# A change to a kernel

A Trainium2 kernel in Tile. Each change is traced through the code before it is run; then its result is given, and at the end why.

## The inputs

From the reference program:

~~~python
D_MODEL = 1024
BATCH = 1
SEQ = 512
DEPTH = 1
N_META = 16
HGRN_HEADS = 8
HGRN_EXPAND = 128
HGRN_FDIM = HGRN_HEADS * HGRN_EXPAND
HGRN_VDIM = D_MODEL
HGRN_HEAD_V = HGRN_VDIM // HGRN_HEADS
CONV_DIM = D_MODEL
CONV_WIDTH = 3
D_FF = 2816
FFN_CONV_WIDTH = 3
CHUNK = 64
EPS = 1e-6
IN_SIZES = (HGRN_FDIM,
            HGRN_FDIM,
            HGRN_VDIM,
            HGRN_VDIM,
            CONV_DIM,
            CONV_DIM,
            CONV_DIM,
            D_MODEL,
            D_MODEL)
IN_TOTAL = sum(IN_SIZES)
kernel_name = "hgrn2_shortconv_gated_hybrid"
_drawn_inputs = setup_inputs
def setup_inputs(seed: int = 0) -> dict:
    key = jax.random.key(seed)
    ks = jax.random.split(key, 16)
    f32 = jnp.float32
    nrm = lambda k, shape, s: jax.random.normal(k, shape, f32) * s
    return {
        "x": nrm(ks[0], (BATCH, SEQ, D_MODEL), 1.0),
        "meta_tokens": nrm(ks[1], (N_META, D_MODEL), 1.0),
        "lb_param": nrm(ks[2], (DEPTH + 1, HGRN_FDIM), 0.1),
        "attn_norm_w": 1.0 + nrm(ks[3], (DEPTH, D_MODEL), 0.02),
        "w_in": nrm(ks[4], (DEPTH, D_MODEL, IN_TOTAL), D_MODEL ** -0.5),
        "hgrn_norm_w": 1.0 + nrm(ks[5], (DEPTH, HGRN_HEAD_V), 0.02),
        "conv_w": nrm(ks[6], (DEPTH, CONV_WIDTH, CONV_DIM), CONV_WIDTH ** -0.5),
        "w_out": nrm(ks[7], (DEPTH, D_MODEL, D_MODEL), D_MODEL ** -0.5),
        "ffn_norm_w": 1.0 + nrm(ks[8], (DEPTH, D_MODEL), 0.02),
        "w_up": nrm(ks[9], (DEPTH, D_MODEL, 2 * D_FF), D_MODEL ** -0.5),
        "ffn_conv_w": nrm(ks[10], (DEPTH, FFN_CONV_WIDTH, D_FF), FFN_CONV_WIDTH ** -0.5),
        "ffn_conv_b": nrm(ks[11], (DEPTH, D_FF), 0.02),
        "w_down": nrm(ks[12], (DEPTH, D_FF, D_MODEL), D_FF ** -0.5),
        "final_norm_w": 1.0 + nrm(ks[13], (D_MODEL,), 0.02),
    }
def setup_inputs(seed=0):
    import zlib
    import numpy as np
    out = dict(_drawn_inputs(seed))
    spreads = {}
    factors = {'lb_param': 8.0,
     'attn_norm_w': 2.991,
     'hgrn_norm_w': 31.369,
     'ffn_norm_w': 15.833,
     'ffn_conv_b': 21.591,
     'final_norm_w': 7.51}
    for name, (base, spread) in spreads.items():
        noise = np.random.default_rng([zlib.crc32(name.encode()), seed]).standard_normal(out[name].shape)
        drawn = base * np.exp(spread * noise) if base else spread * noise
        out[name] = __import__('jax').numpy.asarray(drawn.astype(out[name].dtype))
    for name, factor in factors.items():
        out[name] = (out[name] * factor).astype(out[name].dtype)
    return out
~~~

## The kernel

This version passes the check below. Parts that the changes do not touch are left out, as marked.

~~~python
from contextlib import ExitStack
import concourse.bass as bass
import concourse.tile as tile
from concourse import mybir
from concourse._compat import with_exitstack
F32 = mybir.dt.float32
F32R = mybir.dt.float32r
I32 = mybir.dt.int32
AF = mybir.ActivationFunctionType
ALU = mybir.AluOpType
PSUM = bass.MemoryType.PSUM
P = 128
D = 1024
KT = D // P
NMETA = 16
SEQ = 512
L = NMETA + SEQ
T0 = 14
LT = L - T0
TC = 12
LC = L - TC
DFF = 2816
NF = DFF // P
EPS = 1e-6
NCH = SEQ // P
QW = 192
WARM = 40
# ... lines 28 to 40 stand in the diff
               ("lb0", 8), ("lb1", 8)):
    PAR[_n] = (_o, _w)
    _o += _w
NPAR = _o
@with_exitstack
def block_kernel(ctx: ExitStack, tc: tile.TileContext, xT, par, wts, pairs, ident, masks, finw, out):
# ... lines 47 to 60 stand in the diff
        next_unit[0] += 1
        raw = wpool.tile([P, KT, P], F32, name=f"wr{u}", tag="wr")
        n = KT // parts
        return raw, [lambda i=i: nc.sync.dma_start(raw[:, i:i + n, :], wts[u, :, i:i + n, :])
                     for i in range(0, KT, n)]
    def split_unit(raw, parts=1):
        h = whl.tile([P, KT, P], F32R, name="wh", tag="wh")
        lo = whl.tile([P, KT, P], F32R, name="wl", tag="wl")
        n = KT // parts
        def part(i):
            act.copy(h[:, i:i + n, :], raw[:, i:i + n, :])
            dve.tensor_tensor(lo[:, i:i + n, :], raw[:, i:i + n, :], h[:, i:i + n, :].bitcast(F32),
                              op=ALU.subtract)
        return h, lo, [lambda i=i: part(i) for i in range(0, KT, n)]
    def load_unit():
        raw, loads = fetch()
        h, lo, parts = split_unit(raw)
        loads[0]()
        parts[0]()
        return h, lo
    def mm3(ps, wh, wl, rh, rl, spans, first, last):
        at = 512 - (spans[0][1] - spans[0][0]) if len(spans) > 1 else 0
        outs = []
        for a, b in spans:
            outs.append((ps[:, at:at + b - a], a, b))
            at += b - a
        for o, a, b in outs:
            pe.matmul(o, wh, rh[:, a:b], start=first, stop=False)
            pe.matmul(o, wh, rl[:, a:b], start=False, stop=False)
        for o, a, b in outs:
            pe.matmul(o, wl, rh[:, a:b], start=False, stop=last)
    def res(ps, spans):
        n0 = spans[0][1] - spans[0][0]
        at = 512 - n0 if len(spans) > 1 else 0
        return ps[:, at:at + spans[-1][1] - spans[0][0]]
    pending = []
    beat = [0, 5]
    def tick():
        beat[0] += 1
# ... lines 100 to 106 stand in the diff
        turn[0] += 1
        return pool.tile([P, 1024], F32, name="psm", tag="psm")
    def mtile(rh, rl, spans, unit=None):
        h, lo = unit or load_unit()
        ps = new_ps()
        for k in range(KT):
            mm3(ps, h[:, k, :], lo[:, k, :], rh[k], rl[k], spans, k == 0, k == KT - 1)
            tick()
        return ps
    FULL = ((0, L // 2), (L // 2, L))
    PART = ((T0, T0 + 256), (T0 + 256, L))
    CONV = ((TC, TC + LC // 2), (TC + LC // 2, L))
    LATE = ((0, 256), (256, LT))
    def split(dst_h, dst_l, src):
        act.copy(dst_h, src)
        dve.tensor_tensor(dst_l, src, dst_h.bitcast(F32), op=ALU.subtract)
    def split_scaled(dst_h, dst_l, src, w):
        act.activation(dst_h, src, AF.Copy, scale=w)
        dve.scalar_tensor_tensor(dst_l, src, w, dst_h.bitcast(F32), op0=ALU.mult, op1=ALU.subtract)
    def evac(ps, spans, dst, r):
        dve.tensor_tensor(dst, res(ps, spans), r, op=ALU.mult)
# ... lines 128 to 145 left out
        dve.scalar_tensor_tensor(dst, t, 1.5, y, op0=ALU.add, op1=ALU.mult)
    def spread_rstd(dst, acc, bank, pool, n):
# ... lines 148 to 155 left out
        for c, o in enumerate(offs):
            dg = pool.tile([P, P], F32, name="dg", tag="dg", bufs=2)
            if c % 2:
                act.activation(dg, id_t, AF.Copy, scale=r[:, c:c + 1])
# ... lines 160 to 162 left out
                pe.matmul(bank(0)[:, o:o + P], ones, dg, start=True, stop=True)
            else:
                pe.matmul(bank(1)[:, 16:16 + n - SEQ], ones, dg[:, P - n + SEQ:], start=True, stop=True)
# ... lines 166 to 172 stand in the diff
    def load_x(k):
        nc.sync.dma_start(xt[k], xT[k * P:(k + 1) * P, :])
    nc.sync.dma_start(par_t, par)
    heads[0][1][0]()
    load_x(0)
    heads[1][1][0]()
    load_x(1)
    for i in range(1, 4):
        heads[0][1][i]()
        heads[1][1][i]()
# ... lines 183 to 194 left out
    def pr(name, i=0, n=1):
        o, _ = PAR[name]
        return par_t[:, o + i:o + i + n]
    onesD = const.tile([P, P], F32, name="onesD")
    one1 = const.tile([P, 1], F32, name="one1")
# ... lines 200 to 213 left out
    lb = const.tile([P, KT], F32, name="lb")
    lbc = const.tile([P, KT], F32, name="lbc")
    dve.tensor_tensor(lbm, pr("lb0", 0, 8), pr("lb1", 0, 8), op=ALU.max)
    dve.tensor_tensor(lbe0, pr("lb0", 0, 8), lbm, op=ALU.subtract)
    dve.tensor_tensor(lbe1, pr("lb1", 0, 8), lbm, op=ALU.subtract)
    act.activation(lbe0, lbe0, AF.Exp)
    act.activation(lbe1, lbe1, AF.Exp)
    dve.tensor_tensor(lbe1, lbe0, lbe1, op=ALU.add)
# ... lines 222 to 304 stand in the diff
        Vt = p2.tile([P, NCH, P], F32, name="Vt", tag="Vt")
        act.copy(Vt, psv)
        pm = pmisc.tile([P, 512], F32, name="pm", tag="pm")
        pe.transpose(pm[:M1, :P], V[:, :M1], id_t)
        Vm = p2.tile([M1, P], F32, name="Vm", tag="Vm")
        act.copy(Vm, pm[:M1, :P])
        yield
        G = Gs[0]
        nc.gpsimd.tensor_copy(G[:, :, :14], F[:, 1:15].unsqueeze(1).to_broadcast([P, 2, 14]))
        nc.gpsimd.tensor_copy(G[:, 1, 14:15], F[:, 15:16])
# ... lines 315 to 372 left out
        ps = pqk.tile([P, NCH, P], F32, name="psq", tag="psq")
# ... lines 374 to 422 left out
        rs = p2.tile([P, NCH + 1], F32, name="rs", tag="rs")
        rsqrt(rs, ss, P, p2, NCH + 1, "o")
        on = p2.tile([P, NCH, P], F32, name="on", tag="on", bufs=1)
        dve.tensor_tensor(on, po, rs[:, :NCH].unsqueeze(2).to_broadcast([P, NCH, P]), op=ALU.mult)
        dve.tensor_scalar(om, om, rs[:2, NCH:], None, op0=ALU.mult)
        yield
        ps = pqk.tile([P, NCH, P], F32, name="psq", tag="psq")
        for c in range(NCH):
            pe.transpose(ps[:, c, :], on[:, c, :], id_t)
        pms = pmisc.tile([P, 512], F32, name="pm", tag="pm")
# ... lines 433 to 509 stand in the diff
        fa[i] = fp2.tile([P, LT], F32, name="fa", tag="fa")
        return lambda: evac(ps, LATE, fa[i], rstd2)
    def early_val(i, unit):
        ps = mtile(vh, vl, MAIN1, unit)
        val[i] = fp2.tile([P, SEQ], F32, name="fv", tag="fv")
        return lambda: dve.tensor_tensor(val[i], ps[:, :SEQ], rstd2[:, 2:], op=ALU.mult)
    def gate(i):
        a = fa[i]
        g = fp2.tile([P, SEQ], F32, name="fg", tag="fg")
        act.activation(g, a[:, 2:], AF.Identity, bias=pr("fb", i), scale=pr("fconv", 3 * i + 2))
        for d in (1, 2):
            dve.scalar_tensor_tensor(g, a[:, 2 - d:LT - d], pr("fconv", 3 * i + 2 - d), g,
                                     op0=ALU.mult, op1=ALU.add)
        act.activation(g, g, AF.Silu)
        dve.tensor_tensor(g, g, val[i], op=ALU.mult)
        split(*gs[i], g)
    with tc.tile_pool(name="rp1", bufs=1) as rp:
        acc = fp2.tile([P, LT], F32, name="acc", tag="fa")
        for k in range(KT):
            ps = mtile(mh, ml, LATE)
            hk = xt[k][:, T0:]
            dve.tensor_tensor(hk, res(ps, LATE), hk, op=ALU.add)
            split_scaled(vh[k], vl[k], hk, pr("ffn", k))
            add_square(acc, hk, rp, LT, k)
        first = early_a(0, load_unit())
        ahead = load_unit()
# ... lines 536 to 629 stand in the diff
    for q, (f, i) in enumerate(units):
        unit = ahead
# ... lines 632 to 642 stand in the diff
    HT = [[xt[4 * q + c][:, :512] for q in range(2)] for c in range(NCH)]
    for q in range(2):
        ts = [new_ps(), new_ps()]
        for c in range(NCH):
            bank = ts[c // 2][:, c % 2 * 512:c % 2 * 512 + 512]
            for i in range(4):
# ... lines 649 to 700 stand in the diff
        nonlocal n
        if n % 2 == 0:
            wcur[:] = [w.rearrange("p k n -> p (k n)") for w in load_unit()]
# ... lines 704 to 706 left out
    def down3(o, g, c, w, first, last):
        gh, gl = (x[:, c * P:(c + 1) * P] for x in gs[g])
        wh, wl = w
        pe.matmul(o, gh, wh, start=first, stop=False)
        pe.matmul(o, gh, wl, start=False, stop=False)
        pe.matmul(o, gl, wh, start=False, stop=last)
    def down_part(grp):
        for q in range(2):
            ts = [new_ps(), new_ps()]
            banks = [ts[c // 2][:, c % 2 * 512:c % 2 * 512 + 512] for c in range(NCH)]
            for g in grp:
                w = down_block()
                for c in range(NCH):
                    down3(banks[c], g, c, w, g == grp[0], g == grp[-1])
                if g != grp[-1]:
                    yield
            for c in range(NCH):
                dve.tensor_tensor(HT[c][q], banks[c], HT[c][q], op=ALU.add)
            yield
    work = iter(())
    def more():
# ... lines 728 to 748 stand in the diff
    ss = tp.tile([P, NCH, 2], F32, name="ssf")
    junk = tp.tile([P, 512], F32, name="junkf")
    grp = spans[-1]
    ws = [[down_block() for _ in grp] for q in range(2)]
    for c in range(NCH):
        ps = new_ps()
        for q in range(2):
            o = ps[:, q * 512:(q + 1) * 512]
            for g, w in zip(grp, ws[q]):
# ... lines 758 to 772 left out
def _masks():
# ... lines 774 to 776 left out
    for lev, m in enumerate((1, 4, 16)):
        at = 0
# ... lines 779 to 784 left out
def kernel(**inputs):
    import numpy as np
    import concourse.bacc as bacc
    from concourse.bass_utils import run_bass_kernel_spmd
    a = {k: np.asarray(v) for k, v in inputs.items()}
    xT = np.ascontiguousarray(np.concatenate([a["meta_tokens"], a["x"][0]], axis=0).T)
    def cols(v, n):
        return v.reshape(n, P).T
    def taps(w, n):
        return w.reshape(3, n, P).transpose(2, 1, 0).reshape(P, 3 * n)
    par = np.ascontiguousarray(np.concatenate([
        cols(a["attn_norm_w"][0], 8), cols(a["hgrn_norm_w"][0], 1), taps(a["conv_w"][0], 8),
# ... lines 797 to 819 stand in the diff
        args.append(nc.dram_tensor(f"in_{name}", v.shape, mybir.dt.from_np(v.dtype),
                                   kind="ExternalInput").ap())
    args.append(nc.dram_tensor("out_0", (SEQ, D), F32, kind="ExternalOutput").ap())
# ... lines 823 to 826 left out
~~~

## The check

Each version is built for the chip and then run in the instruction-level simulator with its race detector on. The run must end, and the outputs must be finite and agree with the reference within bounds. A version can fail by a data race, a semaphore race, a deadlock, NaN or inf, wrong values, a read of memory that it has not written, or a refusal by the build. The simulator fills memory that was never written with NaN and refuses most reads of bytes that still belong to an earlier tile. Tile gives a tile its slot at its first write; tiles of one tag take their slots in the order in which the code first writes them, while other ready work may be reordered; a deadlock over slots is found when the kernel is built.

## Change 1, to the kernel above

~~~diff
--- before.py
+++ after.py
@@ -28,13 +28,12 @@
 GROUPS = (6, 6, 6, 4)
 G0 = EARLY = GROUPS[0]
 COLS = {"q": 0, "f": 1, "i": 2, "g": 3, "b": 4, "c": 5, "x": 6, "ga": 7, "gb": 8}
-def unit_order():
-    out = [(n, 0) for n in ("f", "q", "i")]
-    for j in range(KT):
-        if j + 1 < KT:
-            out += [(n, j + 1) for n in ("f", "q", "i")]
-        out += [(n, j) for n in ("b", "c", "x", "g", "ga", "gb")]
-    return out
+FIRST = [("f", 0), ("q", 0), ("i", 0), ("c", 0), ("x", 0), ("b", 0), ("gb", 0)]
+SINGLE = [("i", 1)] + [u for j in range(1, KT) for u in ([("i", j + 1)] if j + 1 < KT else []) + [("b", j), ("gb", j)]]
+PAIRS = [("f", "q", 1), ("g", "ga", 0)]
+for _j in range(1, KT):
+    PAIRS += ([("f", "q", _j + 1)] if _j + 1 < KT else []) + [("c", "x", _j), ("g", "ga", _j)]
+HL = L // 2
 PAR = {}
 _o = 0
 for _n, _w in (("attn", 8), ("hg", 1), ("conv", 24), ("ffn", 8), ("fconv", 66), ("fb", 22),
@@ -47,14 +46,18 @@
     nc = tc.nc
     dve, act, pe = nc.vector, nc.scalar, nc.tensor
     const = ctx.enter_context(tc.tile_pool(name="const", bufs=1))
-    xpool = ctx.enter_context(tc.tile_pool(name="xpool", bufs=1))
+    big = ctx.enter_context(tc.tile_pool(name="big", bufs=1))
     wpool = ctx.enter_context(tc.tile_pool(name="wpool", bufs=3))
     whl = ctx.enter_context(tc.tile_pool(name="whl", bufs=4))
-    pmain = ctx.enter_context(tc.tile_pool(name="pmain", bufs=2, space=PSUM))
     scan = ExitStack()
+    ppair = scan.enter_context(tc.tile_pool(name="ppair", bufs=1, space=PSUM))
     pqk = scan.enter_context(tc.tile_pool(name="pqk", bufs=2, space=PSUM))
     po_pool = scan.enter_context(tc.tile_pool(name="po", bufs=1, space=PSUM))
     pmisc = scan.enter_context(tc.tile_pool(name="pmisc", bufs=1, space=PSUM))
+    def home(i, dtype=F32, n=528, name="t"):
+        return big.tile([P, 528], dtype, name=f"{name}{i}", tag=f"b{i}")[:, :n]
+    def pbank(i):
+        return ppair.tile([P, 512], F32, name="pr", tag=f"pr{i}", bufs=1 + (i == 0))
     next_unit = [0]
     def fetch(parts=1):
         u = next_unit[0]
@@ -100,7 +103,7 @@
         if pending and beat[0] > 0 and beat[0] % beat[1] == 0:
             if next(pending[0], "end") == "end":
                 pending.pop(0)
-    mains = [pmain]
+    mains = []
     turn = [0]
     def new_ps():
         pool = mains[turn[0] // 2 % len(mains)]
@@ -166,7 +169,7 @@
         act.copy(dst[:, :SEQ], bank(0)[:, :SEQ])
         act.copy(dst[:, SEQ:], bank(1)[:, 16:16 + n - SEQ])
     par_t = const.tile([P, NPAR], F32, name="par_t")
-    xt = [xpool.tile([P, L], F32, name=f"xt{k}", tag=f"xt{k}") for k in range(KT)]
+    xt = [home(k, name="xt") for k in range(KT)]
     id_t = const.tile([P, P], F32, name="id_t")
     mk_t = const.tile([P, 3, QW], I32, name="mk_t")
     heads = [fetch(4) for _ in range(2)]
@@ -222,83 +225,184 @@
     dve.reciprocal(lbe1, lbe1)
     dve.tensor_tensor(lb, lbe0, lbe1, op=ALU.mult)
     dve.tensor_scalar(lbc, lb, -1.0, 1.0, op0=ALU.mult, op1=ALU.add)
-    mg_pool = ctx.enter_context(tc.tile_pool(name="mg", bufs=1, side="right"))
-    mh = [mg_pool.tile([P, 516], F32R, name=f"mh{k}", tag=f"mh{k}")[:, :LT] for k in range(KT)]
-    ml = [mg_pool.tile([P, 516], F32R, name=f"ml{k}", tag=f"ml{k}")[:, :LT] for k in range(KT)]
+    hp = ctx.enter_context(tc.tile_pool(name="hp", bufs=1, side="right"))
+    next_pair = [0]
+    def pair_weights():
+        w = pairs[next_pair[0]]
+        next_pair[0] += 1
+        x = wpool.tile([P, KT, P], F32, name="wr", tag="wr")
+        nc.sync.dma_start(x, w[:, 0:2].rearrange("p a (j n) -> p (a j) n", n=P))
+        t = hp.tile([P, 4 * L], F32, name="wt", tag="wt", bufs=2)[:, :4 * 512].rearrange("p (a n) -> p a n", a=4)
+        nc.sync.dma_start(t[:, 1:3, :], w[:, 1:3])
+        nc.sync.dma_start(t[:, 0, :], w[:, 2])
+        nc.sync.dma_start(t[:, 3, :], w[:, 3])
+        out = {}
+        def halves(src, names):
+            n = 4 * len(names)
+            t = "" if n == KT else "s"
+            h = whl.tile([P, n, P], F32R, name="wh", tag="wh" + t, bufs=4 if n == KT else 1)
+            lo = whl.tile([P, n, P], F32R, name="wl", tag="wl" + t, bufs=4 if n == KT else 1)
+            act.copy(h, src)
+            dve.tensor_tensor(lo, src, h.bitcast(F32), op=ALU.subtract)
+            for q, nm in enumerate(names):
+                out[nm] = (h[:, 4 * q:4 * q + 4], lo[:, 4 * q:4 * q + 4])
+        def blocks(a, b):
+            return t[:, a:b, :].rearrange("p a (j n) -> p (a j) n", n=P)
+        halves(x, ("M12", "M11"))
+        xf = x.rearrange("p (a j) n -> p a (j n)", a=2)
+        for q in (1, 2):
+            dve.tensor_tensor(t[:, q, :], t[:, q, :], t[:, 3, :], op=ALU.add)
+        dve.tensor_tensor(t[:, 3, :], t[:, 2, :], xf[:, 1, :], op=ALU.add)
+        halves(blocks(2, 4), ("S1", "S2"))
+        s4f = hp.tile([P, L], F32, name="s4", tag="ct", bufs=2)[:, :512]
+        s4 = s4f.rearrange("p (j n) -> p j n", j=4)
+        dve.tensor_tensor(s4f, t[:, 3, :], xf[:, 0, :], op=ALU.add)
+        halves(blocks(0, 2), ("M22", "S3"))
+        halves(s4, ("S4",))
+        return out
+    def product(ps, w, c, start):
+        h, lo = w
+        for j in range(4):
+            ch, cl = cmb[c, j // 2]
+            ch, cl = ch[:, j % 2], cl[:, j % 2]
+            pe.matmul(ps, h[:, j], ch, start=start and j == 0, stop=False, skip_group_check=True)
+            pe.matmul(ps, h[:, j], cl, start=False, stop=False, skip_group_check=True)
+            pe.matmul(ps, lo[:, j], ch, start=False, stop=j == 3, skip_group_check=True)
+            if j % 2:
+                tick()
+    def keep(r, n, w):
+        c = hp.tile([P, HL], F32, name=n, tag="c1" if n == "c3" else n)[:, :w]
+        act.copy(c, r)
+        return c
+    class Pair:
+        def __init__(self, w, sink, width, fill):
+            self.w, self.sink, self.width, self.fill = w, sink, width, fill
+            self.r1, self.r2, self.r3 = (pbank(q)[:, :width] for q in range(3))
+            product(self.r1, w["M11"], "U11", True)
+        def middle(self):
+            w, r1, r2, r3, n = self.w, self.r1, self.r2, self.r3, self.width
+            c1 = keep(r1, "c1", n)
+            product(r2, w["M12"], "U21", True)
+            self.sink.n1a(r2, c1)
+            product(r1, w["S2"], "D6", False)
+            self.c2 = keep(r1, "c2", n)
+            product(r3, w["S1"], "D5", True)
+            self.fill()
+            product(r1, w["S3"], "D7", False)
+            self.sink.n2b(r3, keep(r1, "c3", n))
+            self.fill()
+        def last(self):
+            product(self.r1, self.w["M22"], "D4", False)
+            self.sink.n2a(self.r1)
+            product(self.r3, self.w["S4"], "U22", False)
+            self.sink.n1b(self.r3, self.c2)
+    cmb = {}
+    def plain(c, src, jp, n):
+        for t, hl in zip(cmb[c, jp], "hl"):
+            if hl == "h":
+                act.copy(t, src)
+            else:
+                dve.tensor_tensor(t, src, cmb[c, jp][0].bitcast(F32), op=ALU.subtract)
+    def combos(hn, jp, n, total, lone):
+        A, B = slice(0, n), slice(total - n, total)
+        u11, u12 = hn[0][:, :, A], hn[0][:, :, B]
+        u21, u22 = hn[1][:, :, A], hn[1][:, :, B]
+        for c, u in [("U11", u11), ("U21", u21), ("U22", u22)] + ([("U12", u12)] if lone else []):
+            plain(c, u, jp, n)
+            yield
+        def piece():
+            return hp.tile([P, L], F32, name="ct", tag="ct", bufs=2)[:, :2 * n].rearrange("p (j n) -> p j n", j=2)
+        d5 = piece()
+        dve.tensor_tensor(d5, u11, u12, op=ALU.subtract)
+        plain("D5", d5, jp, n)
+        yield
+        d6 = piece()
+        dve.scalar_tensor_tensor(d6, d5, -1.0, u22, op0=ALU.mult, op1=ALU.subtract)
+        plain("D6", d6, jp, n)
+        yield
+        d4 = piece()
+        dve.scalar_tensor_tensor(d4, d6, -1.0, u21, op0=ALU.mult, op1=ALU.subtract)
+        plain("D4", d4, jp, n)
+        yield
+        d7 = piece()
+        dve.tensor_tensor(d7, u22, u12, op=ALU.subtract)
+        plain("D7", d7, jp, n)
+        yield
+    def normed(src, name, r, n, jp):
+        t = hp.tile([P, 4 * L], F32, name="hn", tag="wt", bufs=2)
+        hn = [t[:, h * 2 * n:(h + 1) * 2 * n].rearrange("p (j n) -> p j n", j=2) for h in range(2)]
+        for j in range(2):
+            for h in range(2):
+                k = 4 * h + 2 * jp + j
+                dve.scalar_tensor_tensor(hn[h][:, j, :], src(k), pr(name, k), r, op0=ALU.mult, op1=ALU.mult)
+        return hn
     ph = ExitStack()
     p1 = ph.enter_context(tc.tile_pool(name="ph1", bufs=1))
-    z0 = [p1.tile([P, L], F32, name=f"z0{i}") for i in range(2)]
-    uh = [p1.tile([P, L], F32R, name=f"uh{k}", tag=f"uh{k}") for k in range(KT)]
-    ul = [p1.tile([P, L], F32R, name=f"ul{k}", tag=f"ul{k}") for k in range(KT)]
+    uh = [home(8 + k, F32R, name="uh") for k in range(KT)]
+    ul = [home(16 + k, F32R, name="ul") for k in range(KT)]
     rstd = p1.tile([P, L], F32, name="rstd")
     Ks = [p1.tile([P, L + 1], F32, name=f"K{i}") for i in range(2)]
-    Vs = [p1.tile([P, L + 1], F32, name=f"V{i}") for i in range(2)]
+    V_t = p1.tile([P, L + 1], F32, name="V")
     Fs = [p1.tile([P, L + 1], F32, name=f"F{i}") for i in range(2)]
     As = [p1.tile([P, NCH, P], F32, name=f"A{i}") for i in range(2)]
-    Qs = [p1.tile([P, LT], F32, name=f"Q{i}") for i in range(2)]
-    cx = p1.tile([P, LC], F32, name="cx")
+    Qs = [p1.tile([P, L], F32, name=f"Q{i}") for i in range(2)]
+    nc.gpsimd.memset(V_t[:, L:], 0.0)
     for i in range(2):
         nc.gpsimd.memset(Ks[i][:, L:], 0.0)
-        nc.gpsimd.memset(Vs[i][:, L:], 0.0)
         nc.gpsimd.memset(Fs[i][:, L:], 1.0)
         nc.gpsimd.memset(As[i], 0.0)
+    HALF = (slice(0, HL), slice(HL, L))
+    def raw3(o, wh, wl, rh, rl, first, last):
+        pe.matmul(o, wh, rh, start=first, stop=False)
+        pe.matmul(o, wh, rl, start=False, stop=False)
+        pe.matmul(o, wl, rh, start=False, stop=last)
+    def raw_unit(unit, sink):
+        h, lo = unit
+        for i, at in enumerate(HALF):
+            o = pbank(1 - i)[:, :HL]
+            for k in range(KT):
+                raw3(o, h[:, k, :], lo[:, k, :], uh[k][:, at], ul[k][:, at], k == 0, k == KT - 1)
+                if k % 2:
+                    tick()
+            sink(o, at)
+    def half_unit(unit, i, sink):
+        h, lo = unit
+        o = pbank(1 - i)[:, :HL]
+        for k in range(KT):
+            rh, rl = cmb[(("U11", "U12"), ("U21", "U22"))[k // 4][i], k % 4 // 2]
+            raw3(o, h[:, k, :], lo[:, k, :], rh[:, k % 2], rl[:, k % 2], k == 0, k == KT - 1)
+            if k % 2:
+                tick()
+        sink(o, HALF[i])
     with tc.tile_pool(name="rp0", bufs=1) as rp:
         acc = rp.tile([P, L], F32, name="acc")
-        firsts = [(split_unit(raw, 4), new_ps()) for raw, _ in heads]
-        sides = ((FULL, L, z0[0]), (PART, LT, z0[1][:, :LT]))
+        firsts = [(split_unit(raw, 4), [pbank(i) for i in q]) for (raw, _), q in zip(heads, ((1, 2), (0, 0)))]
         for k in range(KT):
             if k % 2 == 0:
                 firsts[0][0][2][k // 2]()
             split_scaled(uh[k], ul[k], xt[k], pr("attn", k))
             if k % 2 == 0:
                 firsts[1][0][2][k // 2]()
-            for ((h, lo, _), ps), (spans, _, _) in zip(firsts, sides):
-                mm3(ps, h[:, k, :], lo[:, k, :], uh[k], ul[k], spans, k == 0, k == KT - 1)
+            for (h, lo, _), banks in firsts:
+                for o, at in zip(banks, HALF):
+                    raw3(o[:, :HL], h[:, k, :], lo[:, k, :], uh[k][:, at], ul[k][:, at], k == 0, k == KT - 1)
             if k == 5:
                 h3rd, l3rd, parts = split_unit(third[0])
                 parts[0]()
         for k in range(KT):
             add_square(acc, xt[k], rp, L, k)
-        for (_, ps), (spans, _, z) in zip(firsts, sides):
-            act.copy(z, res(ps, spans))
+        for (_, banks), dst in zip(firsts, (Fs[0], Qs[0])):
+            for o, at in zip(banks, HALF):
+                act.copy(dst[:, at], o[:, :HL])
+        ahead = [load_unit()]
         banks = [pqk.tile([P, NCH * P], F32, name="psq", tag="psq") for _ in range(2)]
         spread_rstd(rstd, acc, lambda i: banks[i], rp, L)
-        act.copy(Vs[0][:, :L], res(mtile(uh, ul, FULL, (h3rd, l3rd)), FULL))
+        raw_unit((h3rd, l3rd), lambda o, at: act.copy(V_t[:, at], o))
     p2 = ph.enter_context(tc.tile_pool(name="ph2", bufs=2))
-    def sig(src, n):
-        s = p2.tile([P, n], F32, name="sg", tag="sg")
-        act.activation(s, src, AF.Sigmoid)
-        return s
-    def fqi(j):
-        b = j % 2
-        if j:
-            ps = mtile(uh, ul, FULL)
-            z = p2.tile([P, L], F32, name="z", tag="z")
-            evac(ps, FULL, z, rstd)
-        else:
-            z = z0[0]
-            dve.tensor_tensor(z, z, rstd, op=ALU.mult)
-        s = sig(z, L)
-        dve.tensor_scalar(Fs[b][:, :L], s, lbc[:, j:j + 1], lb[:, j:j + 1], op0=ALU.mult, op1=ALU.add)
-        act.activation(Ks[b][:, :L], Fs[b][:, :L], AF.Identity, bias=one1, scale=-1.0)
-        if j:
-            ps = mtile(uh, ul, PART)
-            z = p2.tile([P, L], F32, name="z", tag="z")[:, :LT]
-            evac(ps, PART, z, rstd[:, T0:])
-        else:
-            z = z0[1][:, :LT]
-            dve.tensor_tensor(z, z, rstd[:, T0:], op=ALU.mult)
-        s = sig(z, LT)
-        dve.tensor_tensor(Qs[b], z, s, op=ALU.mult)
-        if j:
-            ps = mtile(uh, ul, FULL)
-            evac(ps, FULL, Vs[b][:, :L], rstd)
-        else:
-            dve.tensor_tensor(Vs[b][:, :L], Vs[b][:, :L], rstd, op=ALU.mult)
     M1 = NMETA + 1
     def recur(j, oS):
         b = j % 2
-        K, V, F, Q, A = Ks[b], Vs[b], Fs[b], Qs[b], As[b]
+        K, V, F, Q, A = Ks[b], V_t, Fs[b], Qs[b][:, T0:], As[b]
         psv = pqk.tile([P, NCH, P], F32, name="psq", tag="psq")
         for c in range(NCH):
             pe.transpose(psv[:, c, :], V[:, M1 + c * P:M1 + (c + 1) * P], id_t)
@@ -433,77 +537,217 @@
         pe.transpose(pms[:, :2], om, id_t[:2, :2])
         act.activation(oS[:, 2:], ps.rearrange("p a b -> p (a b)"), AF.Copy, scale=pr("hg"))
         act.activation(oS[:, :2], pms[:, :2], AF.Copy, scale=pr("hg"))
-    def mix(j, oS):
-        r = rstd[:, T0:]
-        ps = mtile(uh, ul, PART)
-        yb = p2.tile([P, LT], F32, name="yb", tag="yb")
-        evac(ps, PART, yb, r)
-        rc = rstd[:, TC:]
-        ps = mtile(uh, ul, CONV)
-        evac(ps, CONV, cx, rc)
-        ps = mtile(uh, ul, CONV)
-        z = p2.tile([P, L], F32, name="z", tag="z")[:, :LC]
-        evac(ps, CONV, z, rc)
-        dve.tensor_tensor(cx, cx, z, op=ALU.mult)
+    def ring(tag="z", bufs=3):
+        return p2.tile([P, L], F32, name=tag, tag=tag, bufs=bufs)
+    def decay(j):
+        b = j % 2
+        F, K = Fs[b][:, :L], Ks[b][:, :L]
+        act.activation(F, F, AF.Sigmoid)
+        act.activation(F, F, AF.Identity, scale=lbc[:, j:j + 1], bias=lb[:, j:j + 1])
+        act.activation(K, F, AF.Identity, bias=one1, scale=-1.0)
+    def minus(dst, r3, c3):
+        dve.scalar_tensor_tensor(dst, r3, -1.0, c3, op0=ALU.mult, op1=ALU.subtract)
+    lo_, hi_ = HALF
+    class FQ:
+        def __init__(self, j):
+            self.j, self.F, self.Q, self.s = j, Fs[j % 2], Qs[j % 2], ring()
+        def n1a(self, r2, c1):
+            dve.tensor_tensor(self.F[:, lo_], r2, c1, op=ALU.add)
+        def n2b(self, r3, c3):
+            minus(self.Q[:, hi_], r3, c3)
+            act.activation(self.s[:, hi_], self.Q[:, hi_], AF.Sigmoid)
+            dve.tensor_tensor(self.Q[:, hi_], self.Q[:, hi_], self.s[:, hi_], op=ALU.mult)
+        def n2a(self, r1):
+            act.activation(self.s[:, lo_], r1, AF.Sigmoid, scale=-1.0)
+            dve.scalar_tensor_tensor(self.Q[:, lo_], r1, -1.0, self.s[:, lo_], op0=ALU.mult, op1=ALU.mult)
+        def n1b(self, r3, c2):
+            dve.tensor_tensor(self.F[:, hi_], r3, c2, op=ALU.add)
+            decay(self.j)
+    def conv(j, cx):
         acc = p2.tile([P, LT], F32, name="cacc", tag="cacc", bufs=1)
-        dve.tensor_scalar(acc, cx[:, 2:], pr("conv", 3 * j + 2), None, op0=ALU.mult)
+        act.activation(acc, cx[:, T0:], AF.Copy, scale=pr("conv", 3 * j + 2))
         for d in (1, 2):
-            dve.scalar_tensor_tensor(acc, cx[:, 2 - d:LC - d], pr("conv", 3 * j + 2 - d), acc,
+            dve.scalar_tensor_tensor(acc, cx[:, T0 - d:L - d], pr("conv", 3 * j + 2 - d), acc,
                                      op0=ALU.mult, op1=ALU.add)
-        dve.tensor_tensor(yb, yb, acc, op=ALU.mult)
-        ps = mtile(uh, ul, PART)
-        z = p2.tile([P, L], F32, name="z", tag="z")[:, :LT]
-        evac(ps, PART, z, r)
-        s = sig(z, LT)
-        ga = p2.tile([P, LT], F32, name="gacc", tag="gacc")
-        dve.tensor_tensor(ga, z, s, op=ALU.mult)
-        ps = mtile(uh, ul, PART)
-        z = p2.tile([P, L], F32, name="z", tag="z")[:, :LT]
-        evac(ps, PART, z, r)
-        s = sig(z, LT)
-        dve.tensor_tensor(ga, ga, s, op=ALU.mult)
-        ps = mtile(uh, ul, PART)
+        return acc
+    class CX:
+        def __init__(self, j):
+            self.j, self.cx, self.x = j, ring("cx", 1), ring()
+        def n1a(self, r2, c1):
+            dve.tensor_tensor(self.cx[:, lo_], r2, c1, op=ALU.add)
+        def n2b(self, r3, c3):
+            minus(self.x[:, hi_], r3, c3)
+        def n2a(self, r1):
+            dve.scalar_tensor_tensor(self.cx[:, lo_], r1, -1.0, self.cx[:, lo_], op0=ALU.mult, op1=ALU.mult)
+        def n1b(self, r3, c2):
+            dve.tensor_tensor(self.cx[:, hi_], r3, c2, op=ALU.add)
+            dve.tensor_tensor(self.cx[:, hi_], self.cx[:, hi_], self.x[:, hi_], op=ALU.mult)
+            y[self.j] = conv(self.j, self.cx)
+    class GA:
+        def __init__(self, j):
+            self.j, self.g, self.a = j, ring("zg", 1), ring("za", 1)
+        def n1a(self, r2, c1):
+            dve.tensor_tensor(self.g[:, lo_], r2, c1, op=ALU.add)
+        def n2b(self, r3, c3):
+            minus(self.a[:, hi_], r3, c3)
+            act.activation(self.a[:, hi_], self.a[:, hi_], AF.Sigmoid)
+        def n2a(self, r1):
+            act.activation(self.a[:, lo_], r1, AF.Sigmoid, scale=-1.0)
+        def n1b(self, r3, c2):
+            g = self.g
+            dve.tensor_tensor(g[:, hi_], r3, c2, op=ALU.add)
+            s = ring()
+            act.activation(s[:, T0:], g[:, T0:], AF.Sigmoid)
+            dve.tensor_tensor(g[:, T0:], g[:, T0:], s[:, T0:], op=ALU.mult)
+            dve.tensor_tensor(g[:, T0:], g[:, T0:], self.a[:, T0:], op=ALU.mult)
+            ga[self.j] = g
+    def parts(at):
+        a = max(at.start, T0)
+        return slice(a - at.start, HL), slice(a - T0, at.stop - T0)
+    def b_gate(j):
+        def sink(o, at):
+            i, t = parts(at)
+            dve.tensor_tensor(y[j][:, t], y[j][:, t], o[:, i], op=ALU.mult)
+        return sink
+    def b_merge(j):
+        s = ring()
+        def sink(o, at):
+            i, t = parts(at)
+            act.activation(s[:, t], o[:, i], AF.Sigmoid)
+            dve.tensor_tensor(y[j][:, t], y[j][:, t], s[:, t], op=ALU.mult)
+        return sink
+    def value(j):
+        return lambda o, at: act.copy(V_t[:, at], o)
+    y, ga, merged = {}, {}, {}
+    oS = {}
+    def begin(j):
+        oS[j] = p2.tile([P, LT], F32, name="oS", tag="oS", bufs=1)
+        pending.append(recur(j, oS[j]))
+    def merge(j):
         while pending:
             if next(pending[0], "end") == "end":
                 pending.pop(0)
-        z = p2.tile([P, L], F32, name="z", tag="z")[:, :LT]
-        evac(ps, PART, z, r)
-        s = sig(z, LT)
-        dve.tensor_tensor(yb, yb, s, op=ALU.mult)
-        dve.tensor_tensor(ga, ga, oS, op=ALU.mult)
-        dve.tensor_tensor(ga, ga, yb, op=ALU.add)
-        split(mh[j], ml[j], ga)
-    fqi(0)
-    for j in range(KT):
-        oS = p2.tile([P, LT], F32, name="oS", tag="oS")
-        beat[:] = ([-10, 6] if j == 0 else [0, 7] if j + 1 < KT else [0, 5])
-        pending.append(recur(j, oS))
+        g = ga[j]
+        merged[j] = home(8 + j, n=LT, name="mg")
+        dve.tensor_tensor(g[:, T0:], g[:, T0:], oS[j], op=ALU.mult)
+        dve.tensor_tensor(merged[j], g[:, T0:], y[j], op=ALU.add)
+    def times(dst):
+        def sink(o, at):
+            dve.tensor_tensor(dst[:, at], o, rstd[:, at], op=ALU.mult)
+        return sink
+    names = ["U11", "U21", "U22", "U12"]
+    for q, c in enumerate(["U12", "U11", "U21", "U22"]):
+        for jp in range(2):
+            cmb[c, jp] = [home(24 + 4 * q + 2 * jp + h, F32R, name="cm").rearrange("p (j n) -> p j n", j=2)
+                          for h in range(2)]
+    def prepare():
+        hns = []
+        for jp in range(2):
+            hns.append(normed(lambda k: xt[k], "attn", rstd, L, jp))
+            yield
+        works = [combos(hns[jp], jp, HL, L, True) for jp in range(2)]
+        for _ in range(4):
+            for w in works:
+                next(w)
+            yield
+        for jp, w in enumerate(works):
+            for q, c in enumerate(["D5", "D6", "D4", "D7"]):
+                cmb[c, jp] = [home((0, 16)[jp] + 2 * q + h, F32R, name="cm").rearrange("p (j n) -> p j n", j=2)
+                              for h in range(2)]
+            yield from w
+    work = [prepare()]
+    def some(n):
+        for _ in range(n):
+            next(work[0], None)
+    for dst in (Fs[0], Qs[0], V_t):
+        dve.tensor_tensor(dst[:, :L], dst[:, :L], rstd, op=ALU.mult)
+    decay(0)
+    s = ring()
+    act.activation(s, Qs[0], AF.Sigmoid)
+    dve.tensor_tensor(Qs[0], Qs[0], s, op=ALU.mult)
+    cx0, x0 = ring("cx", 1), ring()
+    def x_sink(o, at):
+        times(x0)(o, at)
+        dve.tensor_tensor(cx0[:, at], cx0[:, at], x0[:, at], op=ALU.mult)
+        if at is hi_:
+            y[0] = conv(0, cx0)
+    def b0_sink(o, at):
+        z = ring()
+        times(z)(o, at)
+        i, t = parts(at)
+        dve.tensor_tensor(y[0][:, t], y[0][:, t], z[:, at][:, i], op=ALU.mult)
+    def gb0_sink(o, at):
+        z = ring()
+        times(z)(o, at)
+        act.activation(z[:, at], z[:, at], AF.Sigmoid)
+        i, t = parts(at)
+        dve.tensor_tensor(y[0][:, t], y[0][:, t], z[:, at][:, i], op=ALU.mult)
+    for q, sink in enumerate((times(cx0), x_sink, b0_sink, gb0_sink)):
+        unit = ahead.pop()
+        ahead.append(load_unit())
+        some(1)
+        raw_unit(unit, sink)
+        some(1)
+        if q == 0:
+            beat[:] = [-4, 6]
+            begin(0)
+    items = [("s", value(1)), ("p", lambda: FQ(1)), ("p", lambda: GA(0)), ("m", 0)]
+    for j in range(1, KT):
         if j + 1 < KT:
-            fqi(j + 1)
-        mix(j, oS)
+            items += [("p", lambda j=j: FQ(j + 1)), ("s", value(j + 1))]
+        items += [("p", lambda j=j: CX(j)), ("p", lambda j=j: GA(j)), ("s", b_gate(j)),
+                  ("s", lambda j=j: b_merge(j)), ("m", j)]
+    cur = None
+    for q, (kind, arg) in enumerate(items):
+        if kind == "m":
+            if cur:
+                cur.last()
+                cur = None
+            merge(arg)
+            if arg + 1 < KT:
+                beat[:] = [0, 6 if arg + 2 < KT else 4]
+                begin(arg + 1)
+        elif kind == "p":
+            w = pair_weights()
+            nxt = Pair(w, arg(), HL, lambda: None)
+            if cur:
+                cur.last()
+            cur = nxt
+            cur.middle()
+        else:
+            unit = ahead.pop() if ahead else load_unit()
+            sink = arg() if arg.__name__ == "<lambda>" and arg.__code__.co_argcount == 1 else arg
+            half_unit(unit, 0, sink)
+            if cur:
+                cur.last()
+                cur = None
+            some(99)
+            half_unit(unit, 1, sink)
+    some(99)
     ph.close()
     scan.close()
+    pmain = ctx.enter_context(tc.tile_pool(name="pmain", bufs=2, space=PSUM))
+    mains.append(pmain)
     pairs_ps = ExitStack()
     mains.append(pairs_ps.enter_context(tc.tile_pool(name="pmain1", bufs=2, space=PSUM)))
     HW = 258
     fp1 = ctx.enter_context(tc.tile_pool(name="fp1", bufs=1))
     fp2 = ctx.enter_context(tc.tile_pool(name="fp2", bufs=2))
     rstd2 = fp1.tile([P, LT], F32, name="rstd2")
-    ch, cl = {}, {}
-    homes = [(mg_pool, f"m{s}{k}") for s in "hl" for k in range(KT)]
-    homes += [(fp1, f"cb{i}") for i in range(12)]
+    gp0 = ctx.enter_context(tc.tile_pool(name="gp0", bufs=1))
     fa, val, gs = {}, {}, {}
-    gp0 = ctx.enter_context(tc.tile_pool(name="gp0", bufs=1))
-    slots = []
-    def more_slots(pool, n):
-        for _ in range(n):
-            i = len(slots)
-            slots.append((pool.tile([P, SEQ], F32R, name=f"gh{i}"), pool.tile([P, SEQ], F32R, name=f"gl{i}")))
-    more_slots(gp0, G0)
-    up = ExitStack()
-    vpool = up.enter_context(tc.tile_pool(name="vpool", bufs=1))
-    vh = [vpool.tile([P, LT], F32R, name=f"vh{k}", tag=f"vh{k}") for k in range(KT)]
-    vl = [vpool.tile([P, LT], F32R, name=f"vl{k}", tag=f"vl{k}") for k in range(KT)]
+    slots = [(gp0.tile([P, SEQ], F32R, name=f"gh{i}"), gp0.tile([P, SEQ], F32R, name=f"gl{i}")) for i in range(4)]
+    xt = [home(k, name="xr") for k in range(KT)]
+    for k in range(KT):
+        load_x(k)
+    mh, ml = [], []
+    for k in range(KT):
+        mh.append(home(24 + k, F32R, LT, "mh"))
+        ml.append(home(32 + k, F32R, LT, "ml"))
+        split(mh[k], ml[k], merged[k])
+    vt = [*range(16, 24), *range(8, 16)]
+    vh = [home(i, F32R, LT, "vh") for i in vt[:8]]
+    vl = [home(i, F32R, LT, "vl") for i in vt[8:]]
     MAIN1 = ((2, 2 + SEQ),)
     def early_a(i, unit):
         ps = mtile(vh, vl, LATE, unit)
@@ -536,94 +780,17 @@
         ps = new_ps()
         spread_rstd(rstd2, acc, lambda i: ps[:, 512 * i:512 * i + 512], rp, LT)
         first()
-    for c in (4, 0, 5, 1, 3, 6, 2):
-        for t in (ch, cl):
-            for jp in range(2):
-                pool, tag = homes.pop()
-                t[c, jp] = pool.tile([P, 2, HW], F32R, name=f"cmb{len(homes)}", tag=tag)
-    hp = ctx.enter_context(tc.tile_pool(name="hp", bufs=1, side="right"))
-    hn = {}
-    A, B = slice(0, HW), slice(LT - HW, LT)
-    def norm(h, j):
-        k = 4 * h + j
-        if j % 2 == 0:
-            if h == 0:
-                hn["t"] = hp.tile([P, 4 * LT], F32, name="hn", tag="wt", bufs=2)
-            hn[h, j // 2] = hn["t"][:, h * 2 * LT:(h + 1) * 2 * LT].rearrange("p (j n) -> p j n", j=2)
-        dve.scalar_tensor_tensor(hn[h, j // 2][:, j % 2, :], xt[k][:, T0:], pr("ffn", k), rstd2,
-                                 op0=ALU.mult, op1=ALU.mult)
-    def plain(c, src, sign, jp):
-        act.activation(ch[c, jp], src, AF.Copy, scale=sign)
-        if sign > 0:
-            dve.tensor_tensor(cl[c, jp], src, ch[c, jp].bitcast(F32), op=ALU.subtract)
-        else:
-            dve.scalar_tensor_tensor(cl[c, jp], src, -1.0, ch[c, jp].bitcast(F32),
-                                     op0=ALU.mult, op1=ALU.subtract)
-    def combos(jp):
-        u11, u12 = hn[0, jp][:, :, A], hn[0, jp][:, :, B]
-        u21, u22 = hn[1, jp][:, :, A], hn[1, jp][:, :, B]
-        def both(c, x, y):
-            t = hp.tile([P, 2, HW], F32, name="ct", tag="ct", bufs=2)
-            dve.tensor_tensor(t, x, y, op=ALU.subtract)
-            plain(c, t, 1.0, jp)
-            return t
-        t1 = both(4, u12, u11)
-        yield
-        plain(0, u11, -1.0, jp)
-        yield
-        t2 = both(5, u22, t1)
-        yield
-        plain(1, u21, 1.0, jp)
-        yield
-        both(3, u21, t2)
-        yield
-        both(6, u12, u22)
-        yield
-        plain(2, u22, -1.0, jp)
-        yield
-    def prepare():
+    tags = [home(i, F32R, 2 * HW, "cf") for i in range(24, 40)]
+    tags = [fp1.tile([P, 528], F32R, name=f"cb{i}")[:, :2 * HW] for i in range(12)] + tags
+    for c in ("U11", "U21", "U22", "D5", "D6", "D4", "D7"):
         for jp in range(2):
-            for j in (2 * jp, 2 * jp + 1):
-                norm(0, j)
-                norm(1, j)
-                yield
-            yield from combos(jp)
-    work = prepare()
-    def some(n):
-        for _ in range(n):
-            next(work, None)
-    def pair_weights(i):
-        w = pairs[i - EARLY]
-        x = wpool.tile([P, KT, P], F32, name="wr", tag="wr")
-        nc.sync.dma_start(x, w[:, 0:2].rearrange("p a (j n) -> p (a j) n", n=P))
-        t = hp.tile([P, 4 * LT], F32, name="wt", tag="wt", bufs=2)[:, :4 * 512].rearrange("p (a n) -> p a n", a=4)
-        nc.sync.dma_start(t[:, 1:3, :], w[:, 1:3])
-        nc.sync.dma_start(t[:, 0, :], w[:, 2])
-        nc.sync.dma_start(t[:, 3, :], w[:, 3])
-        out = {}
-        def halves(src, names):
-            n = 4 * len(names)
-            t = "" if n == KT else "s"
-            h = whl.tile([P, n, P], F32R, name="wh", tag="wh" + t, bufs=4 if n == KT else 1)
-            lo = whl.tile([P, n, P], F32R, name="wl", tag="wl" + t, bufs=4 if n == KT else 1)
-            act.copy(h, src)
-            dve.tensor_tensor(lo, src, h.bitcast(F32), op=ALU.subtract)
-            for q, nm in enumerate(names):
-                out[nm] = (h[:, 4 * q:4 * q + 4], lo[:, 4 * q:4 * q + 4])
-        def blocks(a, b):
-            return t[:, a:b, :].rearrange("p a (j n) -> p (a j) n", n=P)
-        halves(x, ("M12", "M11"))
-        xf = x.rearrange("p (a j) n -> p a (j n)", a=2)
-        for q in (1, 2):
-            dve.tensor_tensor(t[:, q, :], t[:, q, :], t[:, 3, :], op=ALU.add)
-        dve.tensor_tensor(t[:, 3, :], t[:, 2, :], xf[:, 1, :], op=ALU.add)
-        halves(blocks(2, 4), ("S1", "S2"))
-        s4f = hp.tile([P, 2 * HW], F32, name="s4", tag="ct", bufs=2)[:, :512]
-        s4 = s4f.rearrange("p (j n) -> p j n", j=4)
-        dve.tensor_tensor(s4f, t[:, 3, :], xf[:, 0, :], op=ALU.add)
-        halves(blocks(0, 2), ("M22", "S3"))
-        halves(s4, ("S4",))
-        return out
+            cmb[c, jp] = [tags.pop(0).rearrange("p (j n) -> p j n", j=2) for _ in range(2)]
+    def prepare2():
+        for jp in range(2):
+            hn = normed(lambda k: xt[k][:, T0:], "ffn", rstd2, LT, jp)
+            yield
+            yield from combos(hn, jp, HW, LT, False)
+    work[0] = prepare2()
     some(1)
     units = [(f, i) for i in range(EARLY) for f in (early_a, early_val)][1:]
     weights = None
@@ -632,11 +799,13 @@
         if q + 1 < len(units):
             ahead = load_unit()
         else:
-            weights = pair_weights(EARLY)
+            weights = pair_weights()
         end = f(i, unit)
         some(2)
         end()
         if f == early_val:
+            if len(slots) <= i:
+                slots += [tuple(home(vt[2 * q + h], F32R, SEQ, "gs") for h in range(2)) for q in range(8)]
             gs[i] = slots[i]
             gate(i)
     some(99)
@@ -649,52 +818,23 @@
                 pe.transpose(bank[:, i * P:(i + 1) * P], xt[4 * q + i][:, NMETA + c * P:NMETA + (c + 1) * P], id_t)
         for c in range(NCH):
             act.copy(HT[c][q], ts[c // 2][:, c % 2 * 512:c % 2 * 512 + 512])
-    up.close()
     pairs_ps.close()
     mains.pop()
-    ppair = pairs_ps.enter_context(tc.tile_pool(name="ppair", bufs=1, space=PSUM))
-    more_slots(ctx.enter_context(tc.tile_pool(name="gp1", bufs=1, side="right")), GROUPS[1])
-    def product(ps, w, c, start, stop):
-        h, lo = w
-        for j in range(4):
-            a = start and j == 0
-            z = j == 3
-            pe.matmul(ps, h[:, j], ch[c, j // 2][:, j % 2], start=a, stop=False, skip_group_check=True)
-            pe.matmul(ps, h[:, j], cl[c, j // 2][:, j % 2], start=False, stop=False, skip_group_check=True)
-            pe.matmul(ps, lo[:, j], ch[c, j // 2][:, j % 2], start=False, stop=z, skip_group_check=True)
-    def keep(r, n):
-        c = hp.tile([P, HW], F32, name=n, tag="c1" if n == "c3" else n)
-        act.copy(c, r)
-        return c
-    class Pair:
-        def __init__(self, i, w=None):
+    ppair = pairs_ps.enter_context(tc.tile_pool(name="ppair2", bufs=1, space=PSUM))
+    class Up:
+        def __init__(self, i):
             self.i = i
-            self.w = w or pair_weights(i)
-            self.r1, self.r2, self.r3 = (ppair.tile([P, 512], F32, name="pr", tag=f"pr{q}", bufs=1 + (q == 0))[:, :HW] for q in range(3))
-            product(self.r1, self.w["M11"], 0, True, True)
-        def middle(self):
-            i, w, r1, r2, r3 = self.i, self.w, self.r1, self.r2, self.r3
             fa[i] = fp2.tile([P, LT], F32, name="fa", tag="fa")
             val[i] = fp2.tile([P, SEQ], F32, name="fv", tag="fv")
-            c1 = keep(r1, "c1")
-            product(r2, w["M12"], 1, True, True)
-            dve.tensor_tensor(fa[i][:, :HW], r2, c1, op=ALU.subtract)
-            product(r1, w["S2"], 5, False, True)
-            self.c2 = keep(r1, "c2")
-            product(r3, w["S1"], 4, True, True)
-            more()
-            product(r1, w["S3"], 6, False, True)
-            c3 = keep(r1, "c3")
-            dve.tensor_tensor(val[i][:, 256:], r3[:, 2:], c3[:, 2:], op=ALU.add)
-            more()
-        def last(self):
-            i, w, r1, r3 = self.i, self.w, self.r1, self.r3
-            product(r1, w["M22"], 3, False, True)
-            act.copy(val[i][:, :256], r1[:, 2:])
-            product(r3, w["S4"], 2, False, True)
-            dve.scalar_tensor_tensor(fa[i][:, HW:], r3[:, 2:], -1.0, self.c2[:, 2:],
-                                     op0=ALU.mult, op1=ALU.subtract)
-            gate(i)
+        def n1a(self, r2, c1):
+            dve.tensor_tensor(fa[self.i][:, :HW], r2, c1, op=ALU.add)
+        def n2b(self, r3, c3):
+            minus(val[self.i][:, 256:], r3[:, 2:], c3[:, 2:])
+        def n2a(self, r1):
+            act.activation(val[self.i][:, :256], r1[:, 2:], AF.Copy, scale=-1.0)
+        def n1b(self, r3, c2):
+            dve.tensor_tensor(fa[self.i][:, HW:], r3[:, 2:], c2[:, 2:], op=ALU.add)
+            gate(self.i)
     n = 0
     wcur = []
     def down_block():
@@ -728,21 +868,21 @@
         next(work, None)
     starts = [sum(GROUPS[:i]) for i in range(len(GROUPS))]
     spans = [range(a, a + c) for a, c in zip(starts, GROUPS)]
-    cur = Pair(EARLY, weights)
+    cur = Pair(weights, Up(EARLY), HW, more)
     for prev, grp in zip(spans, spans[1:]):
         for i in grp:
             gs[i] = slots[i - grp[0] + (grp[0] in starts[1::2]) * G0]
         work = down_part(prev)
         for i in grp:
             cur.middle()
-            nxt = Pair(i + 1) if i + 1 < NF else None
+            nxt = Pair(pair_weights(), Up(i + 1), HW, more) if i + 1 < NF else None
             cur.last()
             cur = nxt
         for _ in work:
             pass
     pairs_ps.close()
     mains.append(ctx.enter_context(tc.tile_pool(name="pmain2", bufs=2, space=PSUM)))
-    fw = [mg_pool.tile([P, 512], F32, name=f"fw{q}", tag=f"ml{q}") for q in range(2)]
+    fw = [home(24 + q, n=512, name="fw") for q in range(2)]
     for q in range(2):
         nc.scalar.dma_start(fw[q], finw[q * 512:(q + 1) * 512].partition_broadcast(P))
     tp = ctx.enter_context(tc.tile_pool(name="tp", bufs=1, side="right"))
@@ -797,23 +937,24 @@
         cols(a["ffn_norm_w"][0], 8), taps(a["ffn_conv_w"][0], NF), cols(a["ffn_conv_b"][0], NF),
         cols(a["lb_param"][0], 8), cols(a["lb_param"][1], 8)], axis=1))
     win = a["w_in"][0].reshape(KT, P, 72, P).transpose(2, 1, 0, 3)
-    win = win[[COLS[n] * 8 + j for n, j in unit_order()]]
+    singles = win[[COLS[n] * 8 + j for n, j in FIRST + SINGLE]]
+    def halves(n1, n2):
+        n1, n2 = n1.reshape(P, 2, 512), n2.reshape(P, 2, 512)
+        return np.stack([n1[:, 1], n1[:, 0], n2[:, 1], n2[:, 0]], axis=1)
+    pairs = [halves(win[COLS[n1] * 8 + j], win[COLS[n2] * 8 + j]) for n1, n2, j in PAIRS]
     wout = a["w_out"][0].reshape(KT, P, 8, P).transpose(2, 1, 0, 3)
     wup = a["w_up"][0].reshape(KT, P, 2, NF, P).transpose(3, 2, 1, 0, 4)
     early = wup[:EARLY].reshape(2 * EARLY, P, KT, P)
-    pairs = []
-    for i in range(EARLY, NF):
-        n1, n2 = wup[i].reshape(2, P, 2, 512)
-        pairs.append(np.stack([n1[:, 1], n1[:, 0], n2[:, 1], n2[:, 0]], axis=1))
+    pairs += [halves(*wup[i]) for i in range(EARLY, NF)]
     pairs = np.ascontiguousarray(np.stack(pairs))
     wdn = a["w_down"][0].reshape(NF // 2, 2, P, 2, 512).transpose(0, 3, 2, 1, 4)
     cuts = np.cumsum(GROUPS)[:-1] // 2
     wdn = np.concatenate([g.swapaxes(0, 1).reshape(-1, P, KT, P) for g in np.split(wdn, cuts)])
-    wts = np.ascontiguousarray(np.concatenate([win, wout, early, wdn], axis=0))
+    wts = np.ascontiguousarray(np.concatenate([singles, wout, early, wdn], axis=0))
     ins = {"xT": xT, "par": par, "wts": wts, "pairs": pairs, "ident": np.eye(P, dtype=np.float32),
            "masks": _masks(),
            "finw": np.ascontiguousarray(a["final_norm_w"])}
-    nc = bacc.Bacc("TRN2", target_bir_lowering=False, num_devices=1, dynamic_dma_scratch_size=4096)
+    nc = bacc.Bacc("TRN2", target_bir_lowering=False, num_devices=1, dynamic_dma_scratch_size=1024)
     arrays, args = {}, []
     for name, v in ins.items():
         arrays[f"in_{name}"] = v
~~~

### Trace

1. The diff in order.
   - `unit_order` becomes `FIRST`, `SINGLE`, `PAIRS`.
   - `xpool` and `mg_pool` become `big`, 40 tags b0..b39 of 528 columns. `pmain` leaves the first phase and `ppair` (pr0 x2, pr1, pr2) enters.
   - `pair_weights`, `product`, `Pair`, `combos` and `normed` move up; `V_t` is single.
   - `raw_unit` and `half_unit` replace `mtile` in phase one. Sinks FQ, CX, GA replace `fqi` and `mix`.
   - `merge` writes b8+j. `prepare` builds the combinations in b24..39, b0..7 and b16..23.
   - Phase two reloads `xt`, remaps mh/ml/vh/vl and the slots, and adds `Up`. `fw` uses b24 and b25.
   - The host reorders the weights; the DMA scratch goes from 4096 to 1024.

2. PSUM banks. Phase one has ppair 2+1+1 = 4, pqk 2, po 1, pmisc 1: 8. Phase two has pmain 4 plus pmain1 4, later pmain 4 plus ppair2 4. The heads take `((1, 2), (0, 0))`, four separate banks, so no `start` clears the bits of another open group. This fits.

3. Is the seven-product algebra right under the new signs? The host stacks M12, M11, M22, M21. The code forms S3=M11+M21, S1=M21+M22, S2=S1+M11, S4=S2+M12. Moving side: D5=U11-U12, D6=U12-U11-U22, D4=U11-U12+U22-U21, D7=U22-U12.
   - n1a: M11U11+M12U21.
   - c3 = M11U11+S2D6+S3D7 = -M21U11+M22(U12-U11-U22). Adding r3=S1D5 gives -(M21U12+M22U22), and `minus` negates it.
   - r1 plus M22D4 gives -(M21U11+M22U21); every n2a uses -1.
   - n1b: c2+S1D5+S4U22 = M11U12+M12U22.
   All four hold. In `Up`, HW=258 and B starts at 256, so `[:, 2:]` gives columns 258..513 of fa and 256..511 of val.

4. Do the weights match their consumers? Singles: f0, q0 (heads), i0 (third), c0 (`ahead`), then x0, b0, gb0, i1 inside the loop. Items pop i1, then i2, b1, gb1, up to b7, gb7: 28 in all. Pairs: FQ1, GA0, then FQ2, CX1, GA1, and last CX7, GA7: 22, equal to `PAIRS`; the early-excluded FFN pairs follow on the same counter. `value(j)` is a lambda of two arguments and is passed through; `lambda j=j: b_merge(j)` has argcount 1 and is called. Correct.

5. Can D tiles overwrite xt or ul too early? `some(1)` runs 8 times across the four raw units. Steps 1-2 normalise, 3-6 write U11, U21, U22, U12, 7-8 write D5 and D6 of jp 0 into b0..b3. xt was last read in step 2. D tiles of jp 1 (b16..23, the ul homes) come only in `some(99)` after `half_unit(unit, 0, sink)`, when the raw units are traced. That item's half 0 reads U11/U21 and half 1 reads U12/U22, all written. Closed.

6. Is V overwritten under `recur`? Its first segment transposes `V[:, :M1]` (0..16) and four blocks from 17 to 528, hence every column. After `begin(0)`, beat starts at -4; three raw units give 24 ticks, firing at 6, 12, 18, before value(1). For j=1: `Pair` construction gives 2 ticks, middle 8, half 0 another 4, before V is written; firing occurs at 6. The last value, in item j=6, has beat 6 from merge(5), because 5+2 < 8. So the reads of the old V are traced before the write, and Tile orders the write after them.

7. Can phase-one slots lock? `Pair` r1 uses pr0 while the previous r1 holds the other copy. r2 is last read in n1a, so pr1 is free for `half_unit(…, 0)`. r3 of the old pair ends in `cur.last()` before the new middle writes pr2. wh: the old M22/S3 tile plus three new ones makes 4. The new whs tile waits for the old S4 product, which does not need it. wt: both hn tiles end at `some(99)` before the first `pair_weights()`. ct: d5, d6, d4, d7 each need only the previous one. cx, zg, za, cacc and oS are single, and each is last read before its next first write. No cycle.

8. The recurrence and sinks. FQ writes buffer (j+1)%2 while `recur(j)` reads j%2, and `merge` drains the generator first. y[j] is set by CX.n1b, run by `cur.last()` as GA enters, before `b_gate`. `parts`: lo reads 14..263 into 0..249, hi reads 0..263 into 250..513, 514 columns. `at is hi_` compares the same slice object. Conv reads from T0-2=12. Each DVE operation has at most one PSUM input, and gpsimd gets only SBUF operands.

9. Phase two homes. merged[j] is in b8..15 after uh. `split(mh[k], ml[k], merged[k])` fills b24..39, and vl writes b8..15 after it. xt is rebound before `load_x`, whose closure sees the new list; x returns to b0..7. FFN combinations take cb0..11 and then b24..39 after mh/ml.

10. The early slots are stranger: at i=4, `gs[4]` is b16 and b17, which are vh[0] and vh[1], and `early_a(5)` and `early_val(5)` still read them. Does the slot wait close a cycle? `gate(4)` must wait for those matmuls in its final `split`. Unit 5 needs weights, PSUM, fa and fv. fa[4] and val[4] are read before the split, so their slots free. fg[4] stays held, but gate(5) has the second fg. Nothing in unit 5 depends on gs[4], and ready weight splits can be scheduled ahead of the blocked copy. It drains.

11. SBUF. Phase two: big 84480, wpool 12288, whl 36864, hp 16896+4224+2112=23232, fp1 about 27400, fp2 12304, gp0 16384, together about 212952. Constants add about 5.7 KB and rp1 several more. Against 229376 less the 1024 scratch this leaves single-digit KB. Phase one is about 199 KB before unseen recurrence temporaries, so its exact total cannot be formed. The Trainium skill's SBUF page gives 224 KiB active per partition with the descriptor scratch taken off.

12. Weighing: the algebra, unit order and tile lifetimes close. The riskiest new access is `gs[4]` on vh's homes; the read-only dependence of unit 5 and the second `fg` buffer close it. What remains is space in left-out allocations and scheduler handling of that late release. The forecast is that the version passes.

Verdict before the run: it passes the check (chance of passing: 81 in 100).

### Result

The version passed the check. It also gave the right result on a Trainium2 chip.

## Why change 1 passed

A near version read memory that it had not written, or went out of bounds:

~~~text
RuntimeError: Attempt to read data for sbuf tensor cm22_609 (id: 129) accessed memory that's potentially conflicting with
  - ul22_208 (line 58, id: 49)
~~~

From that version to this one:

~~~diff
--- before.py
+++ after.py
@@ -646,8 +646,4 @@
             hns.append(normed(lambda k: xt[k], "attn", rstd, L, jp))
             yield
-        for q, c in enumerate(["D5", "D6", "D4", "D7"]):
-            for jp in range(2):
-                cmb[c, jp] = [home((0, 16)[jp] + 2 * q + h, F32R, name="cm").rearrange("p (j n) -> p j n", j=2)
-                              for h in range(2)]
         works = [combos(hns[jp], jp, HL, L, True) for jp in range(2)]
         for _ in range(4):
@@ -655,5 +651,8 @@
                 next(w)
             yield
-        for w in works:
+        for jp, w in enumerate(works):
+            for q, c in enumerate(["D5", "D6", "D4", "D7"]):
+                cmb[c, jp] = [home((0, 16)[jp] + 2 * q + h, F32R, name="cm").rearrange("p (j n) -> p j n", j=2)
+                              for h in range(2)]
             yield from w
     work = [prepare()]
@@ -715,5 +714,4 @@
                 cur.last()
             cur = nxt
-            some(2)
             cur.middle()
         else:
@@ -724,5 +722,5 @@
                 cur.last()
                 cur = None
-            some(2)
+            some(99)
             half_unit(unit, 1, sink)
     some(99)
~~~

The easiest place to break is the first `FQ(1)` pair: its `middle()` reads D6, D5 and D7 for both `jp`, and the generator `prepare` must have written them all by then. It takes 14 advances: 2 for `normed`, 4 for the U tiles, 4 for the D tiles of `jp` 0 and 4 for those of `jp` 1. Eight `some(1)` calls reach D6 of `jp` 0. In this version the first item is `value(1)`, and `some(99)` between its two halves runs the remaining six, before any pair is built.

The near version had `some(2)` there and `some(2)` before `cur.middle()`. That makes 12 advances, up to D6 of `jp` 1. `middle()` reads D6 and D5, both written, and then `product(r1, w["S3"], "D7", False)` reads D7 of `jp` 1, which advance 14 would have written. Its high part is home 16 + 2*3 + 0 = 22: the message names `cm22_609`, a read that conflicts with `ul22_208`, the earlier owner of tag b22. The message names the pair of tiles; the count comes from the code. The rules are those of the check section: Tile gives a tile its slot at its first write, and the simulator refuses most reads of bytes that still belong to an earlier tile. The chip run of the passing version gave the right result; the near version on a chip is not run.

The trace in hindsight. Right outcome, but the riskiest access was named as `gs[4]`, while the near version broke on a combination tile read before its write. Step 5 decides it: it counts eight advances and puts the rest in `some(99)`, yet asks only whether D tiles overwrite `xt` or `ul` too early, and never checks the first reads of D5, D6 and D7.
Step 7 has one false phrase, "d5, d6, d4, d7 each need only the previous one": d7 is `u22` minus `u12` and reads no `ct` tile.
Step 10 guessed that the scheduler moves weight splits past the blocked copy; the passed build settles that it drains. Steps 6 and 11 leaned on left-out lines; the pass settles space and the V reads.

To carry over. When a generator prepares tiles in small advances between other work, count its yields against the calls made before the first consumer of its last tile, not only whether its writes come too early for old readers.
